# A change to a kernel

A Trainium2 kernel in raw Bass. Each change is traced through the code before it is run; then its result is given, and at the end why.

## The inputs

From the reference program:

~~~python
D_MODEL = 1024
BATCH = 1
SEQ = 512
DEPTH = 2
DEC_BATCH = 1
DEC_SEQ = 32
PAST_LEN = 256
CHUNK = 64
Q_BLOCK = 128
N_MEM = 256
MEM_HEADS = 4
MEM_HEAD = D_MODEL // MEM_HEADS
MEM_SCALE = MEM_HEAD ** -0.5
RG_WIDTH = D_MODEL // 4
RG_BLOCKS = 4
RG_BLOCK = RG_WIDTH // RG_BLOCKS
CONV_W = 4
LRU_C = 8.0
RW_HEADS = 4
RW_HEAD = 64
RW_WIDTH = RW_HEADS * RW_HEAD
RW_DECAY_LORA = 32
RW_A_LORA = 32
RW_G_LORA = 64
RW_IN = 3 * RW_WIDTH + RW_DECAY_LORA + RW_A_LORA + RW_G_LORA
RW_SPLITS = [RW_WIDTH, 2 * RW_WIDTH, 3 * RW_WIDTH, 3 * RW_WIDTH + RW_DECAY_LORA,
             3 * RW_WIDTH + RW_DECAY_LORA + RW_A_LORA]
GN_EPS = 64e-5
L2_EPS = 1e-12
MLA_HEADS = 8
QK_NOPE = 64
QK_ROPE = 32
V_HEAD = 64
Q_LORA = 256
KV_LORA = 128
MLA_IN = Q_LORA + KV_LORA + QK_ROPE
MLA_WIDTH = MLA_HEADS * V_HEAD
MLA_SCALE = (QK_NOPE + QK_ROPE) ** -0.5
ROPE_BASE = 10000.0
MIX_IN = 2 * RG_WIDTH + RW_IN + MLA_IN
MIX_SPLITS = [RG_WIDTH, 2 * RG_WIDTH, 2 * RG_WIDTH + RW_IN]
EPS = 1e-6
~~~

The reference program's inputs, by name, type and shape:

~~~text
x_prompt: float32 [1, 512, 1024]
x_sample: float32 [1, 32, 1024]
state_rg_conv: float32 [2, 1, 3, 256]
state_rg_h: float32 [2, 1, 256]
state_rw_shift: float32 [2, 1, 896]
state_rw_wkv: float32 [2, 1, 4, 64, 64]
cache_mla_ckv: float32 [2, 1, 256, 128]
cache_mla_krope: float32 [2, 1, 256, 32]
cache_mem_k: float32 [2, 1, 256, 4, 256]
cache_mem_v: float32 [2, 1, 256, 4, 256]
mem_prompt: float32 [1, 256, 1024]
norm_mix: float32 [2, 1024]
w_in: float32 [2, 1024, 1824]
rg_conv_w: float32 [2, 4, 256]
rg_conv_b: float32 [2, 256]
rg_wa: float32 [2, 4, 64, 64]
rg_ba: float32 [2, 256]
rg_wx: float32 [2, 4, 64, 64]
rg_bx: float32 [2, 256]
rg_lambda: float32 [2, 256]
rw_mu: float32 [2, 896]
rw_w0: float32 [2, 256]
rw_w2: float32 [2, 32, 256]
rw_a0: float32 [2, 256]
rw_a2: float32 [2, 32, 256]
rw_g2: float32 [2, 64, 256]
rw_k_k: float32 [2, 256]
rw_k_a: float32 [2, 256]
rw_r_k: float32 [2, 4, 64]
rw_gn_w: float32 [2, 256]
rw_gn_b: float32 [2, 256]
mla_q_norm: float32 [2, 256]
mla_kv_norm: float32 [2, 128]
mla_w_uq: float32 [2, 256, 8, 96]
mla_w_uk: float32 [2, 128, 8, 64]
mla_w_uv: float32 [2, 128, 8, 64]
w_out: float32 [2, 1024, 1024]
norm_mem: float32 [2, 1024]
norm_mem_kv: float32 [2, 1024]
mem_w_q: float32 [2, 1024, 4, 256]
mem_w_k: float32 [2, 1024, 4, 256]
mem_w_v: float32 [2, 1024, 4, 256]
mem_w_o: float32 [2, 4, 256, 1024]
norm_ffn: float32 [2, 1024]
ffn_w1: float32 [2, 1024, 4096]
ffn_w2: float32 [2, 4096, 1024]
norm_final: float32 [1024]
~~~

## The kernel

This version passes the check below. Parts that the changes do not touch are left out, as marked.

~~~python
import numpy as np
import concourse.bass as bass
from concourse import mybir
from contextlib import ExitStack
DEPTH, SEQ, DEC, PAST, D = 2, 512, 32, 256, 1024
T = SEQ + DEC
HALF = T // 2
KT = D // 128
MEM, MHEADS = 256, 4
RG_COLS, CONV = 2, 4
RGW = (CONV - 1) + SEQ + (CONV - 1) + DEC
XCW = RGW - (CONV - 1)
XH = XCW // 2 + 1
RWT = 7
RWW = 1 + SEQ + 1 + DEC
CH = 64
GRP = 128
NG = SEQ // GRP + 1
FR = SEQ + CH
NCH = FR // CH
HEADS, NOPE, ROPE = 8, 64, 32
# ... lines 22 to 24 left out
KEYS = T + PAST
# ... lines 26 to 43 left out
for _name, _w in (("wa", 256), ("wx", 256), ("low", 256), ("uq", 2 * HEADS * 128),
                  ("uk", HEADS * NOPE), ("uv", HEADS * 64), ("ckv", PAST), ("kr", PAST), ("S0", 128)):
# ... lines 46 to 50 left out
for _name, _w in (("ident", 128), ("ones", 128), ("bones", 128), ("mask2", 256), ("lev", 7 * CH),
                  ("id64", CH), ("cos", T), ("sin", T), ("reset", FR), ("maskk", SEQ), ("g_final", 8)):
# ... lines 53 to 55 left out
IN = ["x6", "g0", "g1", "x2", "x3", "x0", "x1", "gate0", "gate1", "cq0", "cq1", "ckv", "x4", "x5", "kr"]
# ... lines 57 to 78 left out
UNITS = [(h, b) for h in range(HEADS) for b in range(5)]
NORM_PARTS = [(0, 2 * GRP), (2 * GRP, T)]
NORM_UNITS = (34, 35, 36)
OUT_ROWS = (0, 1, 4, 5, 6, 7, 2, 3)
PIECES = [(0, T // 2), (T // 2, T), (0, SEQ), (SEQ, KEYS)]
# ... lines 84 to 91 stand in the diff
USES += [("w", len(UNITS) - 2), ("w", len(UNITS) - 1)]
MUNITS = [(h, b) for h in range(MHEADS) for b in range(5)]
MEM_STEPS = [("", 0)] * 18
for _u, (_h, _b) in enumerate(MUNITS):
    MEM_STEPS += [("score", _u), ("turn", _u - 1) if _u else ("", 0),
                  ("weigh", 4 * (_h - 1) + _b) if _h and _b < 4 else ("", 0)] + [("", 0)] * (_b == 4)
# ... lines 98 to 102 left out
def levels_of(g):
    return LEVELS if g < NG - 1 else DEC.bit_length() - 1
# ... lines 105 to 107 left out
def _rec_steps():
    lanes = []
    for groups in LANES:
# ... lines 111 to 116 left out
        lanes.append(lane)
# ... lines 118 to 120 left out
    for pair in zip(*lanes):
        slots += pair
# ... lines 123 to 125 left out
ATT_STEPS = 2 + 2 * len(UNITS) + 1
# ... lines 127 to 137 left out
PER_LAYER = {
# ... lines 139 to 145 left out
    "tok_T": NG, "tok_out": NG, "score_l": NG, "score_l_out": NG, "score_m": NG, "score_m_out": NG,
    "cross": CROSSES, "cross_out": CROSSES, "merge": CROSSES + NG, "merge_out": CROSSES + NG,
    "mv": NG, "mv_out": NG, "solve": NG, "solve_out": NG, "blocks": NG, "blocks_out": NG,
    "state_mm": NCH, "state_out": NCH, "y_out": NCH,
    "gn_sum": 4, "gn_mean": 2, "gn_sq": 2, "gn_var": 1, "gn_ln": 1, "gn_rstd": 2, "g_out": 2, "gn_gated": 2, "rw_y": 2,
# ... lines 151 to 158 stand in the diff
def build(nc, wall, lw_d, vec_d, cst_d, x_d, mem_d, mks_d, mvs_d, outs):
    F32, F32R = mybir.dt.float32, mybir.dt.float32r
    ALU = mybir.AluOpType
    ACT = mybir.ActivationFunctionType
    AX = mybir.AxisListType.X
    ctx = ExitStack()
    with ctx:
        base = nc.sbuf_base + -nc.sbuf_base % 32
        def place(name, col, shape, dtype):
            return nc.alloc_sbuf_tensor_at(name, shape, dtype, offset=base + 4 * col)
        def sem(name):
            return ctx.enter_context(nc.semaphore(name))
        ARENA = 53216
        col = {}
        def carve(at, limit, **shapes):
            got = []
            for name, shape in shapes.items():
                col[name] = at
                got.append(place(name, at, (128,) + shape, F32)[(slice(None),) * (len(shape) + 1)])
                at += int(np.prod(shape))
                at += -at % 8
            assert at - 7 <= limit, (at, limit)
            col["end"] = at
            return got
        xT, hT, ring, lw, vec, derv, cst, rs, stat, last_rows, mrs = carve(
            0, ARENA, xT=(8, T), hT=(8, T), ring=(RING, 8, 128), lw=(NLW,), vec=(DEPTH, NV), derv=(DEPTH, 12),
            cst=(NCST,), rs=(T,), stat=(64,), last_rows=(30,), mrs=(MEM,))
        FIX = col["end"]
        hL = place("hL", col["hT"], [128, 8, T], F32R)
# ... lines 188 to 190 left out
        MIX = FIX + 8 * T + 2 * SPLIT * 1024
        xs, kk, cq, ckv, kr, rg, gate, raw, ell, bneg, aq, ak, aP, aPT = carve(
            MIX, ARENA, xs=(RWT, FR), kk=(2, FR), cq=(2, T), ckv=(T,), kr=(T,), rg=(2, RGW), gate=(2, T),
            raw=(RWT, RWW), ell=(2, FR), bneg=(2, FR), aq=(2, T), ak=(2, KEYS), aP=(2, 512), aPT=(2, 512))
        ringR = place("ringR", col["ring"], [128, RING, 1024], F32R)
        lwL = place("lwL", col["lw"], [128, NLW], F32R)
        cqL = place("cqL", col["cq"], [128, 2, T], F32R)
        aqH = place("aqH", col["aq"], [128, 2, T], F32R)
# ... lines 199 to 204 stand in the diff
                                    et=(T,))
        gx, lat_sq, lat_r, e2 = carve(col["aq"], ARENA - 1096, gx=(2, T), lat_sq=(3, T), lat_r=(2, T), e2=(2, T))
        xc, = carve(ARENA - 1096, ARENA, xc=(2, XCW))
        rh = rgo = xc[:, :, 0:T]
        afr, bf, kf, be, ke = carve(FIX, MIX, afr=(2, 2, FR), bf=(2, FR), kf=(2, FR), be=(2, FR), ke=(2, FR))
        Lc, le = kf, ke
        one = dict(LG=(4, 128), MG=(4, 128), XX=(2, 4, CH), P=(4, CH))
        ctx0 = carve(col["end"], MIX, **one, TK=(3, 256), BK=(2, 256))
        S, = carve(col["end"], MIX, S=(3, 2, CH))
        ctx1 = carve(col["ell"], col["aq"], **{n + "1": v for n, v in one.items()})
        rstd_early, = carve(col["end"], col["aq"], rstd_early=(2, 2 * GRP))
        ctx1 += carve(col["rg"], col["gate"] + 64, TK1=(3, 256), decay=(NCH, 2))
        ctx1 += carve(col["kk"], col["cq"], BK1=(2, 256))
        decay = ctx1.pop(5)
        LG, MG, XX, P, TK, BK = ([a, b] for a, b in zip(ctx0, ctx1))
        yrw = hT[:, 2:4, :]
        mem32, = carve(MIX, ARENA, mem32=(8, MEM))
        msq, = carve(col["kk"], col["cq"], msq=(2, MEM))
        memL = place("memL", MIX, [128, 8, MEM], F32R)
        memH = place("memH", MIX + 8 * MEM, [128, 8, MEM], F32R)
        oT, mq, mks, mvs, mkp, mvp, mP, mPT, sq = carve(
            MIX, ARENA, oT=(8, T), mq=(8, T), mks=(8, MEM), mvs=(2, D), mkp=(8, MEM), mvp=(2, D), mP=(3, 256),
            mPT=(2, 2, T), sq=(2, T))
        hid, = carve(MIX, col["sq"], hid=(2, 8, T))
# ... lines 229 to 231 left out
        def C(name, a, b, rows=slice(0, 128)):
            return cst[rows, CST[name] + a:CST[name] + b]
        def V(l, name, i=0):
            return vec[:, l, VEC[name] + i:VEC[name] + i + 1]
        def W(name, a, b, rows=slice(0, 128)):
            return lw[rows, LW[name] + a:LW[name] + b]
        def bc(ap, n):
            return ap.unsqueeze(1).to_broadcast([ap.shape[0], n, ap.shape[-1]])
        def plain(ap):
            return ap.bitcast(F32)
        def pair(ap, n=2):
            return ap.rearrange("p (a b) -> p a b", a=n)
        ident, ones, bones = (C(n, 0, 128) for n in ("ident", "ones", "bones"))
        rows_of = [slice(0, 64), slice(64, 128)]
        rope, swap, chunk_rows = slice(64, 96), slice(96, 128), slice(QKD, MKD)
# ... lines 247 to 251 left out
        def bank(i, a=0, b=512):
            return PS[:, i * 512 + a:i * 512 + b]
# ... lines 254 to 264 left out
        vstep, astep, setup_abs, setup_exp, setup_vec = (
            sem(n) for n in ("vstep", "astep", "setup_abs", "setup_exp", "setup_vec"))
        s = {n: sem(n) for n in PER_LAYER}
        before = dict(sq_ready=8, sq_added=7, rms_sum=1, rms_rstd=1)
        def at(l, name, i=1):
            return before.get(name, 0) + l * PER_LAYER[name] + i
        def tile_no(l, st, i=0):
            return l * NT + TILE[(st, i)]
        def wait_tile(e, l, st, i):
            e.wait_ge(pe_done, tile_no(l, st, i) + 1)
        def wait_evac(e, l, st, i):
            eng, v = evac_value(l, TILE[(st, i)])
            e.wait_ge(evac[eng], v)
# ... lines 278 to 283 stand in the diff
            same = [u for u in USES[:USES.index(use)] if bank_of(u) == bank_of(use)]
            if not same:
                return
            kind, n = same[-1]
            if kind == "v":
                e.wait_ge(s["v_out"], at(l, "v_out", n + 1))
# ... lines 290 to 296 stand in the diff
            elif n % 4 < 2:
# ... lines 298 to 303 stand in the diff
            for program in (recurrence, attention):
                for _ in program:
                    pass
        def weighed(n):
            return bank(5, 0, n)
        def crossed(x, a=0, b=256):
            return bank(7, 256 * x + a, 256 * x + b)
        def two_banks(x, a, b, rows=slice(0, 128)):
            return PS[rows, 1024 * x:1024 * x + 1024].rearrange("p (h n) -> p h n", h=2)[:, :, a:b]
# ... lines 313 to 316 left out
        def uqH(l, h):
            return pair(ringR[:, slot_of_out(l, h % 2), T:T + 256])
        def uq(w, h):
            return w[:, LW["uq"]:LW["uq"] + 2 * HEADS * 128].rearrange("p (k h n) -> p k h n", k=2, h=HEADS)[:, :, h, :]
        def akL(l, j):
            return akL1[:, :] if j else ringR[:, slot_of_out(l, 2), 0:KEYS]
        def norm_sums(l, i, gate=False):
            if i == 0:
                return pair(bank(5))
            return two_banks((tile_no(l, "out") + (not gate)) % 2, 0, NORM_PARTS[1][1] - NORM_PARTS[1][0])
# ... lines 327 to 332 left out
        def live(g):
            return slice(0, 64 * len(chunks_of(g)))
        def far(g):
            return slice(0, 128) if len(chunks_of(g)) == 2 else rows_of[1]
        def frames(g, c):
            return slice(GRP * g + CH * c, GRP * g + CH * c + CH)
# ... lines 339 to 348 left out
        def _(e):
            def load(n):
# ... lines 351 to 353 left out
                if st == "out" and i < 2:
                    e.wait_ge(s["q_mm"], at(l, "q_mm", 2 * HEADS))
                elif st == "out" and i == 2:
                    e.wait_ge(s["a_score"], at(l, "a_score", 5 * (HEADS - 1)))
# ... lines 358 to 367 left out
            for k in range(8):
                e.wait_ge(y_ready, k + 1)
                e.dma_start(outs["y_out"][:, k, :], hT[:, k, :]).then_inc(stored["y"], 16)
            e.wait_ge(stored["y"], 16 * 8)
        @block.gpsimd
        def _(e):
# ... lines 374 to 383 left out
            for l in range(DEPTH):
# ... lines 385 to 392 left out
                e.tensor_copy(pair(last_rows[:, 26:30]), rh[:, :, SEQ - 1:T:DEC]).then_inc(s["rows_kept"], 1)
# ... lines 394 to 418 left out
                e.wait_ge(s["a_score"], at(l, "a_score", len(UNITS)))
# ... lines 420 to 442 left out
        def _(e):
            def mm(out, a, b, start=True, stop=True):
                return e.matmul(out, lhsT=a, rhs=b, start=start, stop=stop)
# ... lines 446 to 456 left out
            def beside_in(l, i):
                if i == 0:
                    rms(3 * l)
                elif i in (2, 3):
# ... lines 461 to 467 left out
                    rows = slice(32 * m, 32 * m + 32)
# ... lines 469 to 499 left out
            def dense_steps(l, st, group=None, h_from=0):
                for i in range(*((0, {"in": N_IN}.get(st, 8)) if group is None else (8 * group, 8 * group + 8))):
# ... lines 502 to 541 left out
                    if (st, i) == ("out", 1) and l == 0:
                        e.wait_ge(msq_added, 7)
                        mm(bank(6, 0, MEM), ones, msq[:, 0, :]).then_inc(mem_sum, 1)
# ... lines 545 to 549 left out
            for l in range(DEPTH):
# ... lines 551 to 667 left out
                def state(g, c):
# ... lines 669 to 674 left out
                    for t in range(2):
                        for h in range(2):
                            r = rows_of[h]
# ... lines 678 to 700 left out
                def norm_sum(i):
# ... lines 702 to 705 left out
                    for t in range(2):
                        last = mm(norm_sums(l, i)[:, t, :], bones, yrw[:, t, a:b])
                    last.then_inc(s["gn_sum"], 1)
                def norm_squares(i):
# ... lines 710 to 712 left out
                    for t in range(2):
                        last = mm(norm_sums(l, i)[:, t, :], bones, norm_rstd(i)[:, t, :])
                    last.then_inc(s["gn_sum"], 1)
                def norm_gate(i):
# ... lines 717 to 719 left out
                    for t in range(2):
                        last = mm(norm_sums(l, i, True)[:, t, :], W("low", 128 * t, 128 * t + 128, rows_of[1]),
                                  xs[64:128, 6, a:b])
# ... lines 723 to 725 left out
                def project(n):
                    h, p = n // 4, n % 4
                    wait_bank(e, l, ("p", n))
                    o = bank(bank_of(("p", n)))
                    a, b = PIECES[p]
                    if p < 2:
                        e.wait_ge(s["uq_lo"], at(l, "uq_lo", h + 1))
                        for k in range(2):
                            last = three(mm, o[:, 0:b - a], [uqH(l, h)[:, k, :], uq(lwL, h)[:, k, :]],
# ... lines 735 to 744 stand in the diff
                    if u == 0:
                        e.wait_ge(s["marks"], at(l, "marks"))
                    if b == 0:
                        e.wait_ge(s["q_out"], at(l, "q_out", 2 * h + 2))
                        e.wait_ge(s["k_out"], at(l, "k_out", 2 * h + 2))
                    wait_bank(e, l, ("s", u))
                    j = h % 2
                    if b < 4:
                        o, q, keys, rows = bank(bank_of(("s", u)), 0, 128 * b + 128), slice(128 * b, 128 * b + 128), \
                            slice(0, 128 * b + 128), slice(0, MKD)
                    else:
                        o, q, keys, rows = bank(bank_of(("s", u)), 0, KEYS - SEQ)[0:DEC, :], slice(SEQ, T), \
                            slice(SEQ, KEYS), slice(0, QKD)
                    mm(o, aqH[rows, j, q], akH[rows, j, keys], True, False)
                    mm(o, aqH[0:QKD, j, q], akL(l, j)[0:QKD, keys], False, False)
                    mm(o, aqL[0:QKD, j, q], akH[0:QKD, j, keys], False, True).then_inc(s["a_score"], 1)
                def turn(u):
                    h, b = UNITS[u]
                    e.wait_ge(s["a_norm"], at(l, "a_norm", u + 1))
                    if u:
                        e.wait_ge(s["a_T_out"], at(l, "a_T_out", u))
# ... lines 766 to 769 left out
                    else:
                        e.transpose(bank(6, 0, DEC)[0:DEC, :], aP[0:DEC, u % 2, 0:DEC], ident[0:DEC, 0:DEC])
                        for j in range(2):
                            last = e.transpose(bank(6, 128 * j + 128, 128 * j + 128 + DEC),
                                               aP[0:DEC, u % 2, DEC + 128 * j:DEC + 128 * j + 128],
                                               ident[0:DEC, 0:DEC])
                    last.then_inc(s["a_T"], 1)
                def weigh(u):
# ... lines 778 to 795 stand in the diff
                    for p in range(2):
                        project(p)
# ... lines 798 to 807 stand in the diff
                        if u:
                            turn(u - 1)
                        yield
                    turn(len(UNITS) - 1)
                    weigh(len(UNITS) - 2)
                    yield
                    weigh(len(UNITS) - 1)
                e.wait_ge(s["ckv_n"], at(l, "ckv_n"))
                e.wait_ge(s["bonus"], at(l, "bonus", 2))
                for kind, n in USES[:FIRST - 2]:
# ... lines 818 to 820 left out
                    src = ckv[:, 128 * n:128 * n + (128 if n < 4 else DEC)] if n < 5 else \
                        W("ckv", 128 * (n - 5), 128 * (n - 4))
                    wait_bank(e, l, ("v", n))
                    mm(bank(bank_of(("v", n)))[0:src.shape[-1], :], src, W("uv", 0, 512)).then_inc(s["v_mm"], 1)
# ... lines 825 to 833 left out
                def attention_mem():
                    for kind, n in MEM_STEPS:
                        if kind == "score":
# ... lines 837 to 844 left out
                            m = 128 if b < 4 else DEC
                            keys = mkp if b < 4 else mks
                            for j in range(2):
                                last = mm(bank(4 + u % 2, 0, MEM)[0:m, :], mq[:, 2 * h + j, 128 * b:128 * b + m],
                                          keys[:, 2 * h + j, :], j == 0, j == 1)
                            last.then_inc(s["m_score"], 1)
                        elif kind == "turn":
                            u, m = n, 128 if MUNITS[n][1] < 4 else DEC
# ... lines 853 to 859 left out
                        elif kind == "weigh":
                            h, i = n // 4, n % 4 // 2
                            va, a, b = ((mvp, 0, SEQ), (mvs, SEQ, T))[n % 2]
# ... lines 863 to 865 left out
                            for j in range(2):
                                last = mm(bank(7, 0, b - a), va[:, j, 256 * h + 128 * i:256 * h + 128 * i + 128],
# ... lines 868 to 879 left out
        def _(e):
            steps = 0
            def act(out, in_, f, **kw):
                return e.activation(out, in_, f, **kw)
# ... lines 884 to 888 left out
            def split(n):
# ... lines 890 to 892 left out
                act(wH[:, n % SPLIT], ring[:, n % RING], ACT.Copy).then_inc(w_hi, 1)
# ... lines 894 to 907 left out
            def scaled_hi(l, gain, k):
                act(hH[:, k, :], xT[:, k, :], ACT.Copy, scale=V(l, gain, k)).then_inc(s["h_hi"], 1)
            def mixed_hi(src, k):
                act(hH[:, k, :], src[:, k, :], ACT.Copy).then_inc(s["h_hi"], 1)
# ... lines 912 to 920 left out
            for l in range(DEPTH):
                def uq_hi(h):
# ... lines 923 to 927 left out
                    act(uqH(l, h), uq(lw, h), ACT.Copy).then_inc(s["uq_hi"], 1)
                for i in range(N_IN):
# ... lines 930 to 934 left out
                    elif i == 2:
                        e.wait_ge(s["low_ready"], at(l, "low_ready"))
                        act(xs[0:32, 6, 0:T], xs[0:32, 6, 0:T], ACT.Tanh)
                        act(xs[64:128, 6, 0:T], xs[64:128, 6, 0:T], ACT.Tanh, scale=0.5).then_inc(s["low_tanh"], 1)
# ... lines 939 to 950 left out
                    elif i == 6:
                        e.wait_ge(s["kk_raw"], at(l, "kk_raw"))
                        act(e1, kk[:, :, 0:T], ACT.Square).then_inc(s["kk_sq"], 1)
# ... lines 954 to 980 left out
                    elif i == 12:
                        wait_evac(e, l, "in", IN.index("ckv"))
                        act(lat_sq[:, 0:2, :], cq, ACT.Square)
                        act(lat_sq[:, 2, :], ckv, ACT.Square).then_inc(s["lat_sq"], 1)
                    elif i == 13:
# ... lines 986 to 990 left out
                        for k in range(2):
                            act(cqH(l, k), cq[:, k, :], ACT.Copy).then_inc(s["cq_hi"], 1)
# ... lines 993 to 1000 left out
                def tokens_out(g):
                    x, r = lane_of(g), live(g)
                    e.wait_ge(s["tok_T"], at(l, "tok_T", nth("tokens", g)))
                    act(TK[x][r, 0:2, :], pair(bank(2 * x))[r], ACT.Copy)
                    act(BK[x][r], pair(bank(2 * x + 1))[r], ACT.Copy).then_inc(s["tok_out"], 1)
                def merged_out(g, b):
                    x, r = lane_of(g), live(g)
                    e.wait_ge(s["merge"], at(l, "merge", nth("merge", g, b)))
                    if b < levels_of(g) - 1:
                        act(XX[x].rearrange("p a b n -> p a (b n)"), two_banks(x, 0, 256), ACT.Copy)\
                            .then_inc(s["merge_out"], 1)
                    else:
                        for c in chunks_of(g):
                            last = act(XX[x][rows_of[c], 1, :, :], pair(bank(2 * x + 1, 0, 256), 4)[rows_of[1 - c]],
                                       ACT.Copy)
                        last.then_inc(s["merge_out"], 1)
                        e.wait_ge(s["mv"], at(l, "mv", nth("solve", g)))
                        act(TK[x][r, 2, :], bank(2 * x, 256, 512)[r, :], ACT.Copy).then_inc(s["mv_out"], 1)
                def solved_out(g):
                    x, r = lane_of(g), live(g)
                    e.wait_ge(s["solve"], at(l, "solve", nth("solve", g)))
                    act(TK[x][r, 1:3, :], pair(bank(2 * x))[r], ACT.Copy).then_inc(s["solve_out"], 1)
# ... lines 1023 to 1029 left out
                            merged_out(g, b)
                        elif kind == "solve":
                            solved_out(g)
                        yield
                def norm_early(i):
                    if i == 1:
# ... lines 1036 to 1041 stand in the diff
                    e.wait_ge(s["gn_sum"], at(l, "gn_sum", 2))
                    act(rstd_early, norm_sums(l, 0), ACT.Copy).then_inc(s["gn_var"], 1)
                def group_norm():
                    e.wait_ge(s["y_out"], at(l, "y_out", NCH))
                    split(tile_no(l, "out", 0))
                    mixed_hi(rgo, OUT_ROWS[0])
                    e.wait_ge(s["gn_mean"], at(l, "gn_mean", 2))
                    act(norm_rstd(1), yrw[:, :, slice(*NORM_PARTS[1])], ACT.Square).then_inc(s["gn_sq"], 1)
                    mixed_hi(rgo, OUT_ROWS[1])
                    mixed_hi(hT, OUT_ROWS[2])
# ... lines 1052 to 1055 left out
                    for k in OUT_ROWS[3:6]:
                        mixed_hi(hT, k)
                    split(tile_no(l, "out", 1))
                    e.wait_ge(s["rw_y"], at(l, "rw_y", 2))
                    for k in OUT_ROWS[6:]:
                        mixed_hi(hT, k)
                def queries_hi(n):
                    h, p = n // 4, n % 4
                    e.wait_ge(s["q_sum"], at(l, "q_sum", 2 * h + p + 1))
                    a, b = PIECES[p]
                    act(aqH[0:QKD, h % 2, a:b], hT[0:QKD, h % 2, a:b], ACT.Copy).then_inc(s["q_hi"], 1)
                def keys_hi(n):
# ... lines 1068 to 1101 stand in the diff
                            bias=stat[0:n, 18 + u % 2:19 + u % 2],
                            accum_out=stat[0:n, 20 + u % 2:21 + u % 2]).then_inc(s["a_exp"], 1)
                        if u == NORM_UNITS[0] + 1:
                            norm_early(1)
                        yield
                        if u == NORM_UNITS[2]:
                            norm_early(2)
                        if h + 1 < HEADS and b in (1, 2):
                            queries_hi(4 * (h + 1) + b - 1)
                        if h + 1 < HEADS and b in (2, 3):
# ... lines 1112 to 1114 left out
                        if h + 2 < HEADS and b == 3:
# ... lines 1116 to 1119 left out
                    turned_out(len(UNITS) - 1)
                    head_out(len(UNITS) - 2)
                    yield
                    head_out(len(UNITS) - 1)
                e.wait_ge(s["rows_kept"], at(l, "rows_kept", 2))
                for kind, j in USES[:FIRST - 2]:
# ... lines 1126 to 1130 left out
                    n = DEC if j == 4 else 128
                    e.wait_ge(s["v_mm"], at(l, "v_mm", j + 1))
                    act(values(j)[0:n, :], bank(bank_of(("v", j)))[0:n, :], ACT.Copy).then_inc(s["v_out"], 1)
# ... lines 1134 to 1136 left out
                for i in range(8):
# ... lines 1138 to 1148 left out
                    if i == 5:
                        e.wait_ge(s["mem_scaled"], at(l, "mem_scaled"))
                        act(memH[:, :, :], mem32, ACT.Copy).then_inc(s["mem_hi"], 1)
                    wait_evac(e, l, "out", i)
                    square(3 * l + 1, i)
                for st in ("mk", "mv"):
                    for i in range(8):
# ... lines 1156 to 1165 left out
                        if st == "mk":
                            act(mkp[:, i, :], bank(2 * (tile_no(l, st, i) % 2), 0, 256),
                                ACT.Copy).then_inc(evac["act"], 1)
                        else:
                            o = values_bank(l, i) * 512
                            act(mvp[:, :, 128 * i - 128:128 * i + 128], pair(PS[:, o:o + 1024])[:, :, 0:256],
                                ACT.Copy).then_inc(evac["act"], 1)
# ... lines 1173 to 1178 left out
                def attention_mem():
                    for kind, n in MEM_STEPS:
# ... lines 1181 to 1186 left out
                        elif kind == "turn":
# ... lines 1188 to 1190 left out
                            act(mPT[:, h % 2, :, 128 * b:128 * b + m], pair(bank(6, 0, 256))[:, :, 0:m],
                                ACT.Copy).then_inc(s["m_T_out"], 1)
                        elif kind == "weigh":
                            a, b = ((0, SEQ), (SEQ, T))[n % 2]
                            e.wait_ge(s["m_pv"], at(l, "m_pv", n + 1))
                            act(oT[:, n // 2, a:b], bank(7, 0, b - a), ACT.Copy).then_inc(s["m_o"], 1)
# ... lines 1197 to 1230 left out
        def _(e):
# ... lines 1232 to 1238 left out
            def split(n):
                e.wait_ge(w_hi, n + 1)
                tt(wL[:, n % SPLIT], ring[:, n % RING], plain(wH[:, n % SPLIT]), ALU.subtract).then_inc(w_lo, 1)
# ... lines 1242 to 1249 left out
            def mixed_lo(l, h_from, src, k, j):
                e.wait_ge(s["h_hi"], at(l, "h_hi", h_from + j + 1))
                tt(hL[:, k, :], src[:, k, :], plain(hH[:, k, :]), ALU.subtract).then_inc(s["h_ready"], 1)
# ... lines 1253 to 1286 left out
            for l in range(DEPTH):
# ... lines 1288 to 1293 left out
                def uq_lo(h):
                    e.wait_ge(s["uq_hi"], at(l, "uq_hi", h + 1))
                    tt(uq(lwL, h), uq(lw, h), plain(uqH(l, h)), ALU.subtract).then_inc(s["uq_lo"], 1)
                for i, name in enumerate(IN):
# ... lines 1298 to 1309 left out
                    if name[0] == "x":
                        tt(raw[:, t, 1:1 + SEQ], ps[:, 0:SEQ], rs[:, 0:SEQ], ALU.mult)
                        tt(raw[:, t, 2 + SEQ:RWW], ps[:, SEQ:T], rs[:, SEQ:T], ALU.mult).then_inc(evac["dve"], 1)
# ... lines 1313 to 1326 left out
                    elif name[:2] == "cq":
                        tt(cq[:, t, :], ps, rs, ALU.mult).then_inc(evac["dve"], 1)
                    elif name == "ckv":
                        tt(ckv, ps, rs, ALU.mult).then_inc(evac["dve"], 1)
# ... lines 1331 to 1336 left out
                    elif name[0:2] == "ga":
                        tt(gate[:, t, :], ps, rs, ALU.mult).then_inc(evac["dve"], 1)
                    else:
                        tt(rg[:, t, 3:3 + SEQ], ps[:, 0:SEQ], rs[:, 0:SEQ], ALU.mult)
                        tt(rg[:, t, 6 + SEQ:RGW], ps[:, SEQ:T], rs[:, SEQ:T], ALU.mult).then_inc(evac["dve"], 1)
# ... lines 1342 to 1361 left out
                    elif i == 7:
                        e.wait_ge(s["rg_ln"], at(l, "rg_ln"))
                        tt(ru, ru, xc, ALU.subtract).then_inc(s["rg_q"], 1)
# ... lines 1365 to 1382 left out
                    elif i == 10:
                        link(ts(gx, gx, 0.044715, 1.0, ALU.mult, ALU.add))
                        tt(gx, gx, gate, ALU.mult).then_inc(s["rg_gelu_in"], 1)
                    elif i == 11:
# ... lines 1387 to 1389 left out
                        stt(rgo, gate, 0.5, rh, ALU.mult, ALU.mult).then_inc(s["rg_done"], 1)
                    elif i == 12:
# ... lines 1392 to 1396 left out
                        stt(ckv, ckv, V(l, "kv_norm"), lat_r[:, 1, :], ALU.mult, ALU.mult).then_inc(s["ckv_n"], 1)
# ... lines 1398 to 1400 left out
                    elif i == 13:
                        e.wait_ge(s["rows_kept"], at(l, "rows_kept", 2))
                        for t in range(2):
                            e.wait_ge(s["rk_sum"], at(l, "rk_sum", t + 1))
                            tt(bonus[:, t, :], Q(2 + t), xs[:, 4 + t, 0:T], ALU.mult).then_inc(s["bonus"], 1)
                e.wait_ge(s["frames_zeroed"], at(l, "frames_zeroed"))
                def decay_sums(i):
# ... lines 1408 to 1416 left out
                    tt(by_chunk(le), by_chunk(Lc), end, ALU.subtract).then_inc(s["decay_cum"], 1)
                def factors(i):
# ... lines 1419 to 1426 left out
                    tt(afr[:, 1, :, :], xs[:, 0:2, :], afr[:, 1, :, :], ALU.mult).then_inc(s["factors"], 1)
# ... lines 1428 to 1461 left out
                def states_out(g, c):
# ... lines 1463 to 1465 left out
                    e.tensor_copy(S[:, 2 if n == NCH - 1 else (n + 1) % 2, :, :], pair(bank(2 * x + c, 128, 256))).then_inc(s["state_out"], 1)
# ... lines 1467 to 1486 left out
                def norm_mean(i):
                    y = yrw[:, :, slice(*NORM_PARTS[i])]
                    e.wait_ge(s["gn_sum"], at(l, "gn_sum", 2 * i + 1))
                    stt(y, norm_sums(l, i), -1.0 / 64, y, ALU.mult, ALU.add).then_inc(s["gn_mean"], 1)
                def norm_gated(i):
                    cols = slice(*NORM_PARTS[i])
# ... lines 1493 to 1500 left out
                def norm_end(i):
                    y = yrw[:, :, slice(*NORM_PARTS[i])]
                    e.wait_ge(s["gn_rstd"], at(l, "gn_rstd", i + 1))
                    link(tt(y, y, norm_rstd(i), ALU.mult))
                    tt(y, y, bonus[:, :, slice(*NORM_PARTS[i])], ALU.add).then_inc(s["rw_y"], 1)
                def group_norm():
# ... lines 1507 to 1509 left out
                    for j in range(8):
# ... lines 1511 to 1517 left out
                        mixed_lo(l, 8, hT if k >= 2 else rgo, k, j)
                def queries_out(n):
                    h, p = n // 4, n % 4
                    if h >= 2:
                        e.wait_ge(s["a_score"], at(l, "a_score", 5 * (h - 1)))
# ... lines 1523 to 1525 left out
                    q, ps = hT[:, h % 2, a:b], bank(bank_of(("p", n)), 0, b - a)
                    tt(q[0:QKD, :], ps[0:QKD, :], C("cos", a, b, slice(0, QKD)), ALU.mult)
# ... lines 1528 to 1530 left out
                def queries_lo(n):
# ... lines 1532 to 1534 left out
                    tt(aqL[0:QKD, h % 2, a:b], hT[0:QKD, h % 2, a:b], plain(aqH[0:QKD, h % 2, a:b]),
                       ALU.subtract).then_inc(s["q_out"], 1)
                def rotary_keys_lo(j):
                    tt(akL(l, j)[rope, 0:T], kr[rope, :], plain(akH[rope, j, 0:T]), ALU.subtract)
                    tt(akL(l, j)[rope, T:KEYS], W("kr", 0, PAST, rope), plain(akH[rope, j, T:KEYS]), ALU.subtract)
                def keys_lo(n):
# ... lines 1541 to 1548 stand in the diff
                    ts(stat[0:n, 18 + u % 2:19 + u % 2], stat[0:n, 16 + u % 2:17 + u % 2], -scale, None,
                       ALU.mult).then_inc(s[name + "_max"], 1)
                def normalise(u, name, p, n, nk):
                    e.wait_ge(s[name + "_exp"], at(l, name + "_exp", u + 1))
                    r = stat[0:n, 22 + u % 2:23 + u % 2]
                    link(e.reciprocal(r, stat[0:n, 20 + u % 2:21 + u % 2]))
                    m = p[0:n, u % 2, 0:nk]
                    ts(m, m, r, None, ALU.mult).then_inc(s[name + "_norm"], 1)
                def size(b):
                    return (128, 128 * b + 128) if b < 4 else (DEC, KEYS - SEQ)
                def attention():
                    for j in range(2):
                        e.tensor_copy(akH[rope, j, 0:T], kr[rope, :])
                        ins = e.tensor_copy(akH[rope, j, T:KEYS], W("kr", 0, PAST, rope))
# ... lines 1563 to 1571 left out
                    for u, (h, b) in enumerate(UNITS):
                        if u == 0:
                            queries_lo(1)
                        maximum(u, "a", *size(b), MLA_SCALE, bank_of(("s", u)))
# ... lines 1576 to 1583 left out
                        if h + 1 < HEADS and b < 2:
                            queries_out(n + b)
                        if h + 1 < HEADS and b in (2, 3):
                            queries_lo(n + b - 2)
                        if h + 2 < HEADS and b == 4:
# ... lines 1589 to 1592 left out
                        if h + 1 < HEADS and b in (2, 3):
# ... lines 1594 to 1598 left out
                for i in range(8):
# ... lines 1600 to 1606 left out
                    if i == 6:
                        e.wait_ge(s["mem_hi"], at(l, "mem_hi"))
                        tt(memL[:, :, :], mem32, plain(memH[:, :, :]), ALU.subtract).then_inc(s["memn"], 1)
# ... lines 1610 to 1672 left out
            for k in range(8):
                stt(hT[:, k, :], xT[:, k, :], C("g_final", k, k + 1), rs, ALU.mult, ALU.mult).then_inc(y_ready, 1)
# ... lines 1675 to 1679 left out
def _constants(norm_final):
    f = np.float32
    c = np.zeros((128, NCST), f)
    def put(name, a, rows=slice(0, 128)):
        c[rows, CST[name]:CST[name] + a.shape[1]] = a
    i = np.arange(128)
    row, col = i[:, None], i[None, :]
# ... lines 1687 to 1712 left out
def kernel(**inputs):
# ... lines 1714 to 1718 left out
    def rows(m):
# ... lines 1720 to 1727 left out
    def put(name, at, m, r=slice(0, 128)):
# ... lines 1729 to 1787 left out
    last = o["last_out"]
# ... lines 1789 to 1795 left out
    ckv = o["ckv_out"].transpose(0, 2, 1)[:, None]
# ... lines 1797 to 1802 left out
~~~

## The check

Each version is built for the chip and then run in the instruction-level simulator with its race detector on. The run must end, and the outputs must be finite and agree with the reference within bounds. A version can fail by a data race, a semaphore race, a deadlock, NaN or inf, wrong values, a read of memory that it has not written, or a refusal by the build. The simulator fills memory that was never written with NaN and refuses most reads of bytes that still belong to an earlier tile.

## Change 1, to the kernel above

~~~diff
--- before.py
+++ after.py
@@ -84,8 +84,10 @@
 USES = [("v", j) for j in range(7)] + [("p", p) for p in (2, 3, 0, 1)]
 FIRST = len(USES)
 for _u, (_h, _b) in enumerate(UNITS):
-    USES += [("s", _u)] + [("w", _u - 2)] * (_u > 1)
-    if _h + 1 < HEADS and _b < 4:
+    USES.append(("s", _u))
+    if _u > 1 and UNITS[_u - 2][0] % 2:
+        USES.append(("w", _u - 2))
+    if _h + 1 < HEADS and _b < (2 if _h % 2 == 0 else 4):
         USES.append(("p", 4 * (_h + 1) + _b))
     if _u in NORM_UNITS:
         USES.append(("g", NORM_UNITS.index(_u)))
@@ -151,8 +153,8 @@
     "lat_sq": 1, "lat_sum": 1, "lat_rstd": 1, "cq_n": 1, "ckv_n": 1, "kr_ready": 1,
     "cq_hi": 2, "cq_lo": 1, "uq_hi": HEADS, "uq_lo": HEADS, "marks": 1,
     "v_mm": 7, "v_out": 7, "q_mm": 2 * HEADS, "q_read": 2 * HEADS, "q_sum": 2 * HEADS, "q_hi": 2 * HEADS,
-    "q_out": 2 * HEADS, "k_mm": 2 * HEADS, "k_hi": 2 * HEADS, "k_out": 2 * HEADS,
-    "a_score": 40, "a_max": 40, "a_exp": 40, "a_norm": 40, "a_T": 40, "a_T_out": 40, "a_pv": 40, "a_o": 40,
+    "q_out": 2 * HEADS, "k_mm": HEADS, "k_kept": HEADS, "k_hi": 2 * HEADS, "k_out": 2 * HEADS,
+    "a_score": 40, "a_max": 40, "a_exp": 40, "a_norm": 40, "a_T": 40, "a_T_out": 40, "a_pv": 20, "a_o": 20,
     "m_score": 20, "m_max": 20, "m_exp": 20, "m_norm": 20, "m_T": 20, "m_T_out": 20, "m_pv": 16, "m_o": 16,
     "mem_scaled": 1, "mem_hi": 1, "memn": 1, "hid_sq": 32, "hid_hi": 32, "hid_lo": 32,
 }
@@ -199,6 +201,10 @@
         aqL = place("aqL", col["hT"], [128, 2, T], F32R)
         akH = place("akH", col["ak"], [128, 2, KEYS], F32R)
         akL1 = place("akL1", col["xs"], [128, KEYS], F32R)
+        aPTf, = carve(col["aPT"], ARENA, aPTf=(1024,))
+        odd_turned, = carve(col["kk"] + 512, col["cq"], odd_turned=(384,))
+        k_prompt, = carve(col["xs"] + 2 * FR, col["kk"], k_prompt=(SEQ,))
+        k_others, = carve(col["rg"] + 792, col["gate"] + 64, k_others=(KEYS - SEQ,))
         av, = carve(col["raw"] - 1024, col["ell"] - 2 * T, av=(7, 512))
         bonus, = carve(col["ell"] - 2 * T, col["ell"], bonus=(2, T))
         ra, rix, ru, e1, et = carve(col["aq"], ARENA - 1096, ra=(2, XCW), rix=(2, XCW), ru=(2, XCW), e1=(2, T),
@@ -278,6 +284,22 @@
         def bank_of(use):
             i = USES.index(use)
             return 4 + (i % 2 if i < FIRST else use[0] != "s")
+        def turned(u):
+            h, b = UNITS[u]
+            n = 128 * b + 128 if b < 4 else 3 * DEC
+            if h % 2:
+                return W("wa", 0, n) if b % 2 else odd_turned[:, 0:n]
+            if b == 3:
+                return W("uv", 0, n)
+            at_ = (0, 128, 384, 0, 768)[b]
+            return aPTf[:, at_:at_ + n]
+        def keys_kept(h, p):
+            if p == 3:
+                return k_others[0:64, :]
+            return W("wa", 0, SEQ, rows_of[0]) if h < 2 else k_prompt[0:64, :]
+        def weighed_no(u):
+            h, b = UNITS[u]
+            return 5 * (h // 2) + b + 1
         def values(j):
             return av[:, (j + 2) % 7, :]
         def wait_bank(e, l, use):
@@ -290,7 +312,7 @@
             elif kind == "s":
                 e.wait_ge(s["a_exp"], at(l, "a_exp", n + 1))
             elif kind == "w":
-                e.wait_ge(s["a_o"], at(l, "a_o", n + 1))
+                e.wait_ge(s["a_o"], at(l, "a_o", weighed_no(n)))
             elif kind == "g":
                 name = ("gn_mean", "gn_var", "gn_gated")[n]
                 e.wait_ge(s[name], at(l, name))
@@ -298,6 +320,7 @@
                 e.wait_ge(s["q_read"], at(l, "q_read", 2 * (n // 4) + n % 4 + 1))
             else:
                 e.wait_ge(s["k_out"], at(l, "k_out", 2 * (n // 4) + n % 4 - 1))
+                e.wait_ge(s["k_kept"], at(l, "k_kept", n // 4 + n % 4 - 1))
         def weave(recurrence, attention):
             for turn in TURNS:
                 next(recurrence if turn == "r" else attention, None)
@@ -735,10 +758,10 @@
                                          [cqH(l, k)[:, a:b], cqL[:, k, a:b]], k == 0, k == 1)
                         last.then_inc(s["q_mm"], 1)
                     elif p == 2:
-                        mm(o[0:64, :], W("uk", 64 * h, 64 * h + 64), ckv[:, 0:SEQ]).then_inc(s["k_mm"], 1)
+                        mm(o, W("uk", 64 * h, 64 * h + 128), ckv[:, 0:SEQ]).then_inc(s["k_mm"], 1)
                     else:
-                        mm(o[0:64, 0:DEC], W("uk", 64 * h, 64 * h + 64), ckv[:, SEQ:T])
-                        mm(o[0:64, DEC:DEC + PAST], W("uk", 64 * h, 64 * h + 64),
+                        mm(o[:, 0:DEC], W("uk", 64 * h, 64 * h + 128), ckv[:, SEQ:T])
+                        mm(o[:, DEC:DEC + PAST], W("uk", 64 * h, 64 * h + 128),
                            W("ckv", 0, PAST)).then_inc(s["k_mm"], 1)
                 def score(u):
                     h, b = UNITS[u]
@@ -778,18 +801,18 @@
                     h, b = UNITS[u]
                     e.wait_ge(s["a_T_out"], at(l, "a_T_out", u + 1))
                     wait_bank(e, l, ("w", u))
-                    rows = rows_of[h % 2]
+                    heads = ((h - 1, turned(u - 5)), (h, turned(u)))
                     if b < 4:
-                        o = weighed(128)[rows, :]
                         for j in range(b + 1):
-                            last = mm(o, values(j)[:, 64 * h:64 * h + 64], aPT[:, u % 2, 128 * j:128 * j + 128],
-                                      j == 0, j == b)
+                            for i, m in heads:
+                                last = mm(weighed(128)[rows_of[i % 2], :], values(j)[:, 64 * i:64 * i + 64],
+                                          m[:, 128 * j:128 * j + 128], j == 0, j == b)
                     else:
-                        o = weighed(DEC)[rows, :]
-                        mm(o, values(4)[0:DEC, 64 * h:64 * h + 64], aPT[0:DEC, u % 2, 0:DEC], True, False)
-                        for j in range(2):
-                            last = mm(o, values(5 + j)[:, 64 * h:64 * h + 64],
-                                      aPT[:, u % 2, 128 * j + 128:128 * j + 128 + DEC], False, j == 1)
+                        for j in range(3):
+                            for i, m in heads:
+                                r = slice(0, 128) if j else slice(0, DEC)
+                                last = mm(weighed(DEC)[rows_of[i % 2], :], values(4 + j)[r, 64 * i:64 * i + 64],
+                                          m[r, DEC * j:DEC * j + DEC], j == 0, j == 2)
                     last.then_inc(s["a_pv"], 1)
                 def attention():
                     e.wait_ge(s["cq_lo"], at(l, "cq_lo"))
@@ -798,10 +821,10 @@
                         yield
                     for u, (h, b) in enumerate(UNITS):
                         score(u)
-                        if u >= 2:
+                        if u >= 2 and UNITS[u - 2][0] % 2:
                             weigh(u - 2)
                         yield
-                        if h + 1 < HEADS and b < 4:
+                        if h + 1 < HEADS and b < (2 if h % 2 == 0 else 4):
                             project(4 * (h + 1) + b)
                         if u in NORM_UNITS:
                             norm_early(NORM_UNITS.index(u))
@@ -1036,6 +1059,7 @@
                         e.wait_ge(s["gn_mean"], at(l, "gn_mean", 1))
                         act(rstd_early, yrw[:, :, slice(*NORM_PARTS[0])], ACT.Square).then_inc(s["gn_sq"], 1)
                     elif i == 2:
+                        e.wait_ge(s["gn_var"], at(l, "gn_var"))
                         link(act(rstd_early, rstd_early, ACT.Ln, scale=1.0 / 64, bias=K(C_GN)))
                         act(rstd_early, rstd_early, ACT.Exp, scale=-0.5).then_inc(s["gn_rstd"], 1)
                 def sums_kept():
@@ -1068,34 +1092,38 @@
                     h, p = n // 4, n % 4
                     if h >= 2:
                         e.wait_ge(s["a_score"], at(l, "a_score", 5 * (h - 1)))
-                    e.wait_ge(s["k_mm"], at(l, "k_mm", 2 * h + p - 1))
                     a, b = PIECES[p]
-                    act(akH[0:64, h % 2, a:b], bank(bank_of(("p", n)), 0, b - a)[0:64, :],
-                        ACT.Copy).then_inc(s["k_hi"], 1)
+                    if h % 2:
+                        e.wait_ge(s["k_kept"], at(l, "k_kept", h - 1 + p - 1))
+                        act(akH[0:64, 1, a:b], keys_kept(h - 1, p), ACT.Copy).then_inc(s["k_hi"], 1)
+                        return
+                    e.wait_ge(s["k_mm"], at(l, "k_mm", h + p - 1))
+                    o = bank(bank_of(("p", n)), 0, b - a)
+                    act(akH[0:64, 0, a:b], o[0:64, :], ACT.Copy).then_inc(s["k_hi"], 1)
+                    if h:
+                        e.wait_ge(s["k_out"], at(l, "k_out", 2 * h))
+                    act(keys_kept(h, p), o[64:128, :], ACT.Copy).then_inc(s["k_kept"], 1)
                 def turned_out(u):
                     h, b = UNITS[u]
                     e.wait_ge(s["a_T"], at(l, "a_T", u + 1))
                     if b < 4:
-                        last = act(aPT[:, u % 2, 0:128 * b + 128], bank(6, 0, 128 * b + 128), ACT.Copy)
+                        last = act(turned(u), bank(6, 0, 128 * b + 128), ACT.Copy)
                     else:
-                        act(aPT[0:DEC, u % 2, 0:DEC], bank(6, 0, DEC)[0:DEC, :], ACT.Copy)
-                        last = act(pair(aPT[:, u % 2, 128:384])[:, :, 0:DEC],
-                                   pair(bank(6, 128, 384))[:, :, 0:DEC], ACT.Copy)
+                        act(turned(u)[0:DEC, 0:DEC], bank(6, 0, DEC)[0:DEC, :], ACT.Copy)
+                        last = act(pair(turned(u)[:, DEC:3 * DEC]), pair(bank(6, 128, 384))[:, :, 0:DEC], ACT.Copy)
                     last.then_inc(s["a_T_out"], 1)
                 def head_out(u):
                     h, b = UNITS[u]
                     n = 128 if b < 4 else DEC
-                    e.wait_ge(s["a_pv"], at(l, "a_pv", u + 1))
-                    rows = rows_of[h % 2]
-                    act(hT[rows, 4 + h // 2, 128 * b:128 * b + n], weighed(n)[rows, :],
-                        ACT.Copy).then_inc(s["a_o"], 1)
+                    e.wait_ge(s["a_pv"], at(l, "a_pv", weighed_no(u)))
+                    act(hT[:, 4 + h // 2, 128 * b:128 * b + n], weighed(n), ACT.Copy).then_inc(s["a_o"], 1)
                 def attention():
                     for p in range(2):
                         queries_hi(p)
                         yield
                     for u, (h, b) in enumerate(UNITS):
                         n, nk = (128, 128 * b + 128) if b < 4 else (DEC, KEYS - SEQ)
-                        if u >= 2:
+                        if u >= 2 and UNITS[u - 2][0] % 2:
                             head_out(u - 2)
                         e.wait_ge(s["a_max"], at(l, "a_max", u + 1))
                         act(aP[0:n, u % 2, 0:nk], bank(bank_of(("s", u)), 0, nk)[0:n, :], ACT.Exp, scale=MLA_SCALE,
@@ -1541,8 +1569,13 @@
                     h, p = n // 4, n % 4
                     e.wait_ge(s["k_hi"], at(l, "k_hi", 2 * h + p - 1))
                     a, b = PIECES[p]
-                    tt(akL(l, h % 2)[0:64, a:b], bank(bank_of(("p", n)), 0, b - a)[0:64, :],
-                       plain(akH[0:64, h % 2, a:b]), ALU.subtract).then_inc(s["k_out"], 1)
+                    if h % 2:
+                        e.wait_ge(s["k_kept"], at(l, "k_kept", h - 1 + p - 1))
+                        whole = keys_kept(h - 1, p)
+                    else:
+                        whole = bank(bank_of(("p", n)), 0, b - a)[0:64, :]
+                    tt(akL(l, h % 2)[0:64, a:b], whole, plain(akH[0:64, h % 2, a:b]),
+                       ALU.subtract).then_inc(s["k_out"], 1)
                 def maximum(u, name, n, nk, scale, scores):
                     e.wait_ge(s[name + "_score"], at(l, name + "_score", u + 1))
                     link(e.reduce_max(stat[0:n, 16 + u % 2:17 + u % 2], bank(scores, 0, nk)[0:n, :], AX))
~~~

### Trace

1. Hunks, in order.
 - USES drops ("w") for even heads, and key ("p") uses for odd heads.
 - PER_LAYER: k_mm 16→8, k_kept 8 new, a_pv and a_o 40→20.
 - New SBUF views: aPTf, odd_turned, k_prompt, k_others.
 - New helpers: turned, keys_kept, weighed_no. wait_bank changes for "w" and for key uses.
 - PE: key projection makes two heads at M=128; weigh does a head pair in bank 5; the loop conditions follow USES.
 - ACT: a gn_var wait in norm_early(2), then keys_hi, turned_out, head_out.
 - DVE: keys_lo takes kept keys for odd heads.

2. Extents. FR=576, T=544, KEYS=800, NCH=9. From MIX: xs 0..4032, kk 4032..5184, cq to 6272, ckv to 6816, kr to 7360, rg to 8464, gate after it. odd_turned is kk+512..kk+896, inside 1152. BK1 and msq both end at kk+512, so neither meets it, and memH ends at 4096. k_others is rg+792..rg+1080. TK1 takes 768 and decay 18, padded to 792, so they abut exactly. k_prompt is columns 1152..1664 of xs, past akL1 (0..800). aPTf takes exactly aPT's 1024. `carve` resets col["end"], but the later afr carve resets it again before ctx0 reads it. Space is sound.

3. Does USES match the PE issue order? At step u PE runs score, then weigh(u-2) if that head is odd, then project, then norm_early. USES appends s, w, p, g under the same conditions. For h=0 (even) b=0,1 project only queries 4,5; for h=1 all of 8..11. They agree.

4. Counts. k_mm for head h (even), piece p is h+p-1: head 0 gives 1,2, head 2 gives 3,4, head 6 gives 7,8. k_kept uses the same number in wait_bank (n//4+n%4-1). Odd heads wait on `h - 1 + p - 1`: head 1 on 1,2 and head 7 on 7,8. weighed_no: u=5→1, u=9→5, u=15→6, u=39→20. a_pv and a_o increment in that order, 20 per layer. Totals agree with PER_LAYER.

5. Can the waits circle? At step 8 PE weigh(6) follows project(10) of step 7 in bank 5, and needs k_out 5 and k_kept 3. ACT does keys_hi(10) after its yield at u=7, before head_out(6) at u=8; DVE does its keys_lo after maximum(7). The kept copy for head 2 waits k_out 4, which head 1's keys_lo reached near u=3, and score(5) had already required it. At step 9 weigh(7) needs k_out 6 and k_kept 4, again from work at u=8. No cycle.

6. Are kept keys overwritten early? Head 0 keeps its prompt keys in W("wa", 0, 512) rows 0..63, over wa and wx, both 256 wide and adjacent in the list. k_others is rewritten by head 2 after k_out 4, that is after head 1's DVE reads, and k_out follows k_hi. turned(6) then writes W("wa") after a_T 7; turn(6) sits on PE behind score(5), which waits k_out 4. That closes it. Initially, rg's rows are kept by GpSimd, and ACT waits rows_kept 2 before its key loop.

7. Do turned slots survive? Even heads: b=0 0..128, b=1 128..384, b=2 384..768, b=4 768..864, b=3 in uv (512 wide). turned(0) is read by weigh(5) at step 7 and rewritten by turned_out(10), which waits on turn(10) at step 11. The Trainium skill's tensor engine page says MATMULs complete in program order, so that transpose's increment covers the earlier weigh. Odd heads: b=0,2,4 share odd_turned and b=1,3 share wa. turned(7) overwrites turned(5) after turn(7) at step 8; weigh(5) was at step 7. At the end turn(39) follows weigh(37) of step 39; turned(38) is in wa and turned(39) in odd_turned, distinct. uv is read only by v_mm, before attention on PE.

8. Shapes and accumulation in weigh. b=4: turned is 96 wide; `pair(turned(u)[:, 32:96])` is 2×32, matched to the PSUM source. Reads take rows 0..31 for j=0 and all 128 rows for j=1,2, at columns 32j, so nothing unwritten is read. Two groups interleave in bank 5, one on partitions 0..63, one on 64..127. Is the second start harmful? On the skill's PSUM page a first_mm clears only the quadrants written, and groups in different quadrants are independent. Values finite and right. head_out then takes all 128 rows at once, even head below, odd head above, as before.

9. Key projection. `W("uk", 64 * h, 64 * h + 128)` with h=6 ends at 512, uk's width. The second head lands on rows 64..127. ACT copies rows 64..127 to partitions 0..63, a move merged_out already makes. DVE's odd-head subtraction has both SBUF inputs starting at partition 0, so no quadrant mismatch.

10. Bank conflict: after k_hi, DVE reads rows 0..63 of bank 5 while ACT reads rows 64..127. The two are unordered. The same PSUM page counts collisions by bank and 32-partition quadrant and measured different quadrants clean, so this stands unless the detector is coarser than that.

11. gn_var. With weigh(34) gone, g1 directly follows g0 and waits gn_mean 1; g2 waits gn_var. Does sums_kept still run before norm_early(2) on ACT? In the old order weigh(34) at step 36 waited gn_var and ACT's head_out(34) opened u=36, so sums_kept had to precede that. The new wait is met and orders the Ln behind the copy.

12. Reload of lw. wa and uv are now read by weigh(38), after a_score 40. GpSimd has a wait on a_score 40 whose following lines are left out. If it guarded the next lw load, that would race. The printed lines suggest otherwise: mem32 at MIX overlies akL1, which needs that very wait. W("low") is still read by norm_gate for the second part, whose mean ACT awaits in group_norm after attention, so a whole lw load must come later. The load itself is not printed. Any unseen wait on a_pv or a_o for 40 could not be met either, but none is printed.

13. k_prompt over xs row 2: the recurrence's last readers of that row are not all printed. The h<2 branch delays the first write to u=7, and akL1 over rows 0 and 1 shows factors already done.

14. Weighing: no printed line fails. The riskiest new access is ACT and DVE sharing bank 5, closed by the disjoint quadrants; next is weights reused as slots, closed for turned(6) by score(5)'s k_out wait. What remains is hidden reload or count waits. The forecast is a pass, a data race being the likeliest alternative.

Verdict before the run: it passes the check (chance of passing: 69 in 100).

### Result

The version passed the check. It also gave the right result on a Trainium2 chip.

## Why change 1 passed

A near version failed with a data race:

~~~text
RaceCondition: Single-core race (core 0)
READ(rstd_early_117) without proper synchronization with prior op WRITE(rstd_early_117) which is Activation instruction #265, but this READ is only synchronized with Activation instructions through #262.
Prior Instruction I-16937 : ACT Activation wait:S[gn_sum]>=2 out=[dt.float32@rstd_early_117_set:[[512, 128], [1, 512]]] in=[dt.float32@PS_set+2560:[[4096, 128], [1, 512]], 0, 1, 0] func=ActivationFunctionType.Copy  update:S[gn_var]++1
[cut]
~~~

From that version to this one:

~~~diff
--- before.py
+++ after.py
@@ -1060,4 +1060,5 @@
                         act(rstd_early, yrw[:, :, slice(*NORM_PARTS[0])], ACT.Square).then_inc(s["gn_sq"], 1)
                     elif i == 2:
+                        e.wait_ge(s["gn_var"], at(l, "gn_var"))
                         link(act(rstd_early, rstd_early, ACT.Ln, scale=1.0 / 64, bias=K(C_GN)))
                         act(rstd_early, rstd_early, ACT.Exp, scale=-0.5).then_inc(s["gn_rstd"], 1)
@@ -1094,4 +1095,5 @@
                     a, b = PIECES[p]
                     if h % 2:
+                        e.wait_ge(s["k_kept"], at(l, "k_kept", h - 1 + p - 1))
                         act(akH[0:64, 1, a:b], keys_kept(h - 1, p), ACT.Copy).then_inc(s["k_hi"], 1)
                         return
~~~

The easiest place to break is ACT's early group norm. `sums_kept` copies PSUM into `rstd_early` and increments `gn_var`; `norm_early(2)` then takes `Ln` of the same bytes. Both run on ACT, and queue order does not make the copy's data visible to the next read.

The passing kernel had a wait there through PE. `weigh(34)` at step 36 followed norm use 1 in bank 5, so `wait_bank` made it wait for `gn_var`. ACT's `head_out(34)`, at the head of u=36, waited on its `a_pv`. Unit 34 belongs to head 6, so `if u >= 2 and UNITS[u - 2][0] % 2:` removes both, and `a_max` for u=36 depends on a score issued before the next norm use.

The added `e.wait_ge(s["gn_var"], at(l, "gn_var"))` restores the order. Without it the near version's message names the copy, Activation #265 with `update:S[gn_var]++1`, and a READ of `rstd_early` synchronized only through #262. The message does not print the reader; it is likely the `Ln`. The other line that differs, the `k_kept` wait in `keys_hi`, orders ACT's read of the kept keys behind ACT's own copy of them; the printed message does not concern it.

The rule comes from the message. The Trainium skill's Vector engine page agrees: it reports stale same-engine reads without a semaphore, including a ScalarE accumulator output used as the next op's `scale`. The near version on a chip: not run.

The trace in hindsight. Step 11 decided it: it found the wait lost with `weigh(34)` and the line that replaces it. One clause there is false: "With weigh(34) gone, g1 directly follows g0". Norm use 1 is at step 35, where the removed use is `weigh(33)`; the loss of `weigh(34)` makes norm use 2 follow use 1. The conclusion stands.

The pass settles, for the checker, step 10's doubt about ACT and DVE on different quadrants of bank 5, step 12's about the weight reload and unseen waits for a count of 40, and step 13's about `xs` row 2. Steps 12 and 13 rested partly on left-out lines, as did step 5's place for `keys_hi(10)`. The correct chip run agrees with the pass, but does not prove those orders on every schedule.

To carry over. When a change drops work units from a woven schedule, list the waits that each dropped unit made on every engine, and check whether a later same-engine read after write depended on one of them, even through another engine.
